# A change to a kernel

A Trainium2 kernel in raw Bass. Each change is traced through the code before it is run; then its result is given, and at the end why.

## The inputs

From the reference program:

~~~python
D_MODEL = 1024
BATCH = 1
SEQ = 256
DEPTH = 1
GRID_W = 64
CTX_LEN = 256
N_MIXERS = 2
N_HEADS = 16
HEAD_DIM = D_MODEL // N_HEADS
NA_MAX_ROWS = 8
NA_COLS = 16
POOL_SIZES = (2, 4, 8, 16)
N_POOL_GROUPS = len(POOL_SIZES)
POOL_GROUP_DIM = D_MODEL // N_POOL_GROUPS
N_EXPERTS = 32
TOP_K = 4
D_EXPERT = D_MODEL
SWIGLU_LIMIT = 7.0
SWIGLU_ALPHA = 1.702
RMS_EPS = 1e-6
N_ATTN_LAYERS = (DEPTH + N_MIXERS - 1) // N_MIXERS
N_POOL_LAYERS = DEPTH // N_MIXERS
kernel_name = 'hybrid_natten_pool_moe_dit'
_drawn_inputs = setup_inputs
def setup_inputs(seed: int = 0) -> dict:
    key = jax.random.key(seed)
    ks = jax.random.split(key, 20)
    f32 = jnp.float32
    D = D_MODEL
    nrm = lambda k, shape, s: jax.random.normal(k, shape, f32) * s
    return {
        'x': nrm(ks[0], (BATCH, SEQ, D), 1.0),
        'c': nrm(ks[1], (BATCH, D), 1.0),
        'ctx': nrm(ks[2], (BATCH, CTX_LEN, D), 1.0),
        'c_ctx': nrm(ks[3], (D,), 1.0),
        'ada_w': nrm(ks[4], (DEPTH, D, 6 * D), 0.5 * D ** -0.5),
        'ada_b': nrm(ks[5], (DEPTH, 6 * D), 0.02),
        'norm_g': 1.0 + nrm(ks[6], (DEPTH, 4, D), 0.05),
        'na_w_qkv': nrm(ks[7], (N_ATTN_LAYERS, D, 3 * D), D ** -0.5),
        'na_w_o': nrm(ks[8], (N_ATTN_LAYERS, D, D), D ** -0.5),
        'na_rpb': nrm(ks[9], (N_ATTN_LAYERS, N_HEADS, 2 * NA_MAX_ROWS - 1, 2 * NA_COLS - 1), 0.1),
        'pool_w': nrm(ks[10], (N_POOL_LAYERS, N_POOL_GROUPS, POOL_GROUP_DIM, POOL_GROUP_DIM), POOL_GROUP_DIM ** -0.5),
        'pool_b': nrm(ks[11], (N_POOL_LAYERS, N_POOL_GROUPS, POOL_GROUP_DIM), 0.02),
        'pool_scale': 1.0 + nrm(ks[12], (N_POOL_LAYERS, D), 0.1),
        'moe_w_router': nrm(ks[13], (DEPTH, D, N_EXPERTS), D ** -0.5),
        'moe_b_router': nrm(ks[14], (DEPTH, N_EXPERTS), 0.01),
        'moe_w_up': nrm(ks[15], (DEPTH, N_EXPERTS, D, 2 * D_EXPERT), D ** -0.5),
        'moe_b_up': nrm(ks[16], (DEPTH, N_EXPERTS, 2 * D_EXPERT), 0.02),
        'moe_w_down': nrm(ks[17], (DEPTH, N_EXPERTS, D_EXPERT, D), D_EXPERT ** -0.5),
        'moe_b_down': nrm(ks[18], (DEPTH, N_EXPERTS, D), 0.02),
    }
def setup_inputs(seed=0):
    import zlib
    import numpy as np
    out = dict(_drawn_inputs(seed))
    spreads = {}
    factors = {'na_rpb': 4.332, 'moe_b_up': 8.0, 'moe_b_down': 8.0, 'moe_b_router': 2.778}
    for name, (base, spread) in spreads.items():
        noise = np.random.default_rng([zlib.crc32(name.encode()), seed]).standard_normal(out[name].shape)
        drawn = base * np.exp(spread * noise) if base else spread * noise
        out[name] = __import__('jax').numpy.asarray(drawn.astype(out[name].dtype))
    for name, factor in factors.items():
        out[name] = (out[name] * factor).astype(out[name].dtype)
    return out
~~~

## The kernel

This version passes the check below. Parts that the changes do not touch are left out, as marked.

~~~python
from contextlib import ExitStack
import concourse.bass as bass
import numpy as np
from concourse import mybir
from concourse.alu_op_type import AluOpType as ALU
F32 = mybir.dt.float32
F32R = mybir.dt.float32r
BF16 = mybir.dt.bfloat16
I32 = mybir.dt.int32
ACT = mybir.ActivationFunctionType
AX = mybir.AxisListType
P = 128
D = 1024
TOK = 256
CTX = 256
KC = D // P
# ... lines 17 to 19 left out
E, TOPK = 32, 4
SLOTS = 64
TWICE = (6, 14, 22)
HALVES = (2, 4, 9, 11, 17, 19, 26, 28)
HALF_SLOTS = SLOTS // 2
SMALL_SHARE = TOK * TOPK * len(HALVES) // (E - 2)
MAX_EXTRA = SMALL_SHARE // (HALF_SLOTS + 1) + (TOK * TOPK - SMALL_SHARE) // (SLOTS + 1) + 1
# ... lines 27 to 35 left out
HALF = 512
# ... lines 37 to 51 left out
def build(nc, x, c, ctx_in, c_ctx, ada_w, ada_b, norm_g, w_qkv, w_o, rpb, w_router, b_router,
          w_up, b_up, w_down, b_down, out):
    with ExitStack() as st:
# ... lines 55 to 59 left out
        def sem(name):
            return st.enter_context(nc.semaphore(name))
        pair = [st.enter_context(nc.psum_tensor(f"pair{i}", [P, 2, HALF], F32)) for i in range(4)]
        bank = [pair[i // 2][:, i % 2, :] for i in range(8)]
# ... lines 64 to 66 left out
        tokens = sb("tokens", [P, 4, D])
        extra = sb("extra", [P, 3 * D])
# ... lines 69 to 81 left out
        h2 = q_mem[:, :].rearrange("p (t d) -> p t d", t=2)
        v_round = also("v_round", [P, 4 * D])
        v_mem = sb("v_mem", [P, 4 * D])
# ... lines 85 to 102 left out
        late_high = also("late_high", [P, 4 * D])
        late = sb("late", [P, 4 * D])
        for i in range(4):
            mod_high.append(also("mod_high", [P, D]) if i == 3 else late_high[:, D * i:D * i + D])
            mod.append(sb("mod", [P, D]) if i == 3 else late[:, D * i:D * i + D])
        gate1, shift2, scale2, gate2 = mod
        h_high = [m.rearrange("p (k t) -> p k t", k=2) for m in (mod_high[0], mod_high[1], mod_high[2], mod_high[3][:, :])]
        probs = [extra[:, 512 * i:512 * i + 512] for i in range(4)]
        mod_rows = [extra[:, 2048 + HALF * g:2048 + HALF * g + HALF] for g in range(2)]
        gain_high = late_high[:, 3 * D:4 * D]
        adab = sb("adab", [P, 2, HALF])
# ... lines 114 to 121 left out
        small = pT_mem[:, 0:12 * E].rearrange("p (i e) -> p i e", e=E)
        pick = pT_mem[:, 384:512].rearrange("p (t s) -> p t s", t=2)
# ... lines 124 to 127 left out
        ones = sb("ones", [P, P])
        before = sb("before", [P, P])
        pmod = sb("pmod", [P, 1])
        slot_no = sb("slot_no", [P, 2, SLOTS])
# ... lines 132 to 143 left out
        rstd = sb("rstd", [P, 8, 2])
# ... lines 145 to 150 left out
        xe = hT_mem[:, 0:HALF]
# ... lines 152 to 155 left out
        rank_e, gate_e2 = small[:, 6:8, :], small[:, 4:6, :]
# ... lines 157 to 165 left out
        bsel = tables[0:3 * E, 640:640 + SLOTS // 2].bitcast(BF16)
        gate_slot = sb("gate_slot", [P, 1])
        zeros = sb("zeros", [1, P + HALF], BF16)
# ... lines 169 to 192 left out
        consts = sem("consts")
        dve_step = sem("dve_step")
        adab_zero = sem("adab_zero")
        c_sig, c_silu, c_T, cond_ready = sem("c_sig"), sem("c_silu"), sem("c_T"), sem("cond_ready")
        rows_ready, bc_done = sem("rows_ready"), sem("bc_done")
        sums_done, v_zero, w_rounded = sem("sums_done"), sem("v_zero"), sem("w_rounded")
        ssq_ready, ms_ready, rstd_ready = sem("ssq_ready"), sem("ms_ready"), sem("rstd_ready")
        mod_ready, tr_done, tr_act = sem("mod_ready"), sem("tr_done"), sem("tr_act")
        proj_done, proj_act, proj_dve = sem("proj_done"), sem("proj_act"), sem("proj_dve")
        bias_ready, bias_used = sem("bias_ready"), sem("bias_used")
        s_done, max_ready, exp_ready = sem("s_done"), sem("max_ready"), sem("exp_ready")
        sum_inv, prob_ready, pT_done, pT_ready = sem("sum_inv"), sem("prob_ready"), sem("pT_done"), sem("pT_ready")
        o_done, o_ready = sem("o_done"), sem("o_ready")
        wo_done, x1_ready, h2_ready = sem("wo_done"), sem("x1_ready"), sem("h2_ready")
        in_rows, colsT_done, wr_ready, logit0_done, logit0_ready = sem("in_rows"), sem("colsT_done"), sem("wr_ready"), sem("logit0_done"), sem("logit0_ready")
        x1T_done, x1T_ready, logit_done = sem("x1T_done"), sem("x1T_ready"), sem("logit_done")
# ... lines 209 to 214 stand in the diff
        owner_ready, rT_done, rT_ready, tables_done = sem("owner_ready"), sem("rT_done"), sem("rT_ready"), sem("tables_done")
        tables_ready, rank_ready, bsel_ready, bup_split = sem("tables_ready"), sem("rank_ready"), sem("bsel_ready"), sem("bup_split")
        xe_ready, xeT_done = sem("xe_ready"), sem("xeT_done")
        pick_ready, comb_ready = sem("pick_ready"), sem("comb_ready")
        gather_done, xT_ready, combT_done, combT_ready = sem("gather_done"), sem("xT_ready"), sem("combT_done"), sem("combT_ready")
        glu_done, glu_ready, lin_ready = sem("glu_done"), sem("glu_ready"), sem("lin_ready")
        sig_ready, pre_ready, act_ready = sem("sig_ready"), sem("pre_ready"), sem("act_ready")
        aT_low, aT_high, aT_dve, aT_act = sem("aT_low"), sem("aT_high"), sem("aT_dve"), sem("aT_act")
        y_ready, y_split, slot_gates = sem("y_ready"), sem("y_split"), sem("slot_gates")
        lin_done, y_done = sem("lin_done"), sem("y_done")
        heavy_ready, heavy_counted, over_ready = sem("heavy_ready"), sem("heavy_counted"), sem("over_ready")
        part_done, acc_done = sem("part_done"), sem("acc_done")
        gated, fin_ready = sem("gated"), sem("fin_ready")
        def chunk_here(eng, n):
            twice = any(n % RING in chunks for chunks in ADA0_CHUNKS)
            eng.wait_ge(slot_in[n % RING], 16 * (n // RING + 1 + twice))
# ... lines 231 to 234 left out
        def tiles(b):
            rows = HALF_SLOTS if isinstance(b, int) and b < FIXED and PLACE_OF[b] in HALVES else SLOTS
            return P // rows, rows, D * rows // P
        def place_in_ring(q):
            return q - (q > OUTSIDE)
        def outside_columns(k, n):
            if k < 2:
                return hT_mem[:, 2048 + D * k + HALF * n:2048 + D * k + HALF * n + HALF]
            if k == 2:
                return bdown_mem[:, HALF * n:HALF * n + HALF]
            return hT_mem[:, HALF:2 * HALF] if n == 0 else v_mem[:, 3072:3584]
# ... lines 246 to 267 left out
        def step_columns(s):
            return slot_of(step_chunk(s)), slice(D * (s % 2), D * (s % 2) + D)
# ... lines 270 to 279 left out
        def two_rows(b):
            return by_row(q_mem[:, HALF * b:HALF * b + HALF])
# ... lines 282 to 287 left out
        def wpair(n, i):
            return ring[:, slot_of(n + i // 2), D * (i % 2):D * (i % 2) + D]
        def load_bias(eng, h):
            s = h % BIAS_SLOTS
            for half in range(2):
                first = (h * RPB_ROWS + 5 - half) * RPB_COLS + 15 - (GRID_W - 1)
                src = bass.AP(rpb.tensor, first, [[1, GRID_W], [RPB_COLS, BIAS_ROWS], [1, GRID_W]])
                dst = bias[64 * half:64 * half + 64, s, :]
# ... lines 296 to 308 left out
        def _(sp):
# ... lines 310 to 313 left out
            def source(n):
                if n in QQ:
                    return qkv_2k[QQ.index(n), :, :, 0:D]
                if n < VV:
                    return qkv_2k[n - KK, :, :, D:2 * D]
                if n < ADA1:
                    half, k4 = (n - VV) // 2, (n - VV) % 2
                    return qkv_4k[k4, :, :, 2 * D + HALF * half:2 * D + HALF * half + HALF]
# ... lines 322 to 326 left out
            def load_modulation(x, i):
                n = ADA0_CHUNKS[x][i]
                rows = ada_w[0].rearrange("(i k p) n -> i p k n", p=P, k=4)[i]
                for kind in range(2):
                    c0 = D * kind + TOK * x
# ... lines 332 to 370 left out
            def spread(g):
                sp.wait_ge(mod_rows_ready, g + 1)
                for j in range(4):
                    row = mod[2 * g + j // 2][:, HALF * (j % 2):HALF * (j % 2) + HALF]
# ... lines 375 to 380 left out
            def load_outside(pieces):
                rows = down_4k[0, 1].rearrange("p (k n) -> p k n", k=4)
                for k in pieces:
                    for n in range(1 if k < 3 else 2):
                        c = slice(HALF * n, HALF * n + HALF) if k == 3 else slice(0, D)
                        home = (hT_mem[:, 2048 + D * k:2048 + D * k + D] if k < 2 else bdown_mem if k == 2
# ... lines 387 to 405 left out
            load_chunk(0, 2, 0)
            spread(1)
            sp.wait_ge(s_done, DUOS)
            load_chunk(0, 3, 0)
            sp.wait_ge(bias_used, DUOS)
            load_chunk(0, 4, 0)
            for g in range(2):
                sp.wait_ge(in_mod[g], 256)
            sp.wait_ge(in_rows, 64)
            load_outside((2,))
            sp.wait_ge(bup_split, 1)
            sp.wait_ge(expert_in[0], 16)
            load_chunk(SECOND, 0, 1)
            for j in range(1, 3):
                sp.wait_ge(ring_free, ADA1 + 2 * j)
                sp.wait_ge(expert_in[j], 16)
# ... lines 422 to 428 stand in the diff
            sp.wait_ge(tables_ready, 1)
            for p in range(2, FIXED_PLACES):
                b = PLACE_OF.index(p)
                load_expert(sp.value_load(whose_i[0:1, b:b + 1], min_val=0, max_val=E - 1), p)
                if p == 2:
                    sp.wait_ge(outside_in, 5 * 16)
                    sp.wait_ge(ring_free, EXP + PER)
                    sp.dma_start(bdown, b_down[0]).then_inc(in_bdown, 16)
            last_block = number_of_blocks(sp)
            with sp.Fori(FIXED, last_block) as b:
                e = sp.value_load(whose_i[0:1, bass.ds(b, 1)], min_val=0, max_val=E - 1)
                for j in range(PER - 1):
                    sp.wait_ge(ring_free, b * PER + (EXP + PER * (FIXED_PLACES - FIXED - 1) + j + 1))
                    if j != UPS - 1:
                        load_chunk(e, j, FIXED_PLACES)
                        continue
                    for half, landed in enumerate((expert_in[j], last_up_in)):
                        n = slice(2 * D * half, 2 * D * half + 2 * D)
# ... lines 447 to 449 left out
                for half, landed in enumerate((expert_in[PER - 1], last_in)):
                    n = slice(2 * D * half, 2 * D * half + 2 * D)
                    rows = down_4k[bass.ds(e, 1), 1].rearrange("a p n -> (a p) n")
                    sp.dma_start(expert_chunk(FIXED_PLACES, PER - 1)[:, n], rows[:, n]).then_inc(landed, 16)
            for t in range(2):
                for i in range(2):
                    h = slice(HALF * i, HALF * i + HALF)
# ... lines 457 to 460 left out
        def _(pool):
            g = nc.gpsimd
            n = 0
            g.memset(ones[:, :], 1.0).then_inc(pool_step, 1)
# ... lines 465 to 467 left out
            g.iota(slot_no[:, :, :], [[0, 2], [1, SLOTS]], base=1, channel_multiplier=0,
# ... lines 469 to 480 left out
            g.affine_select(out=before[:, :], in_=ones[:, :], compare_op=ALU.is_gt, fill=0.0, base=0,
                            pattern=[[1, P]], channel_multiplier=-1).then_inc(consts, 1)
            def powers(k, cols):
                pool.wait_ge(ms_ready, k + 1)
                g.tensor_tensor(rstd[:, k, 0:cols], ms[:, k, 0:cols], neghalf[:, 0:1].to_broadcast([P, cols]),
                                ALU.pow).then_inc(rstd_ready, 1)
            pool.wait_ge(adab_zero, 1)
            b0 = ada_b[0][0:2 * D].rearrange("(s x j n) -> s j x n", s=2, x=4, j=2)
# ... lines 489 to 494 left out
            pool.wait_ge(rstd_ready, 1)
# ... lines 496 to 503 left out
            g.tensor_scalar(qcol[:, :], qcol[:, :], -float(WIN // 2), 0.0, ALU.add, ALU.max).then_inc(pool_step, 1)
            pool.wait_ge(pool_step, 6)
            g.tensor_scalar(qcol[:, :], qcol[:, :], float(GRID_W - WIN), 0.0, ALU.min, ALU.add).then_inc(pool_step, 1)
# ... lines 507 to 512 left out
            g.tensor_tensor(wmask[:, :], wtmp[:, 0, :], wtmp[:, 1, :], ALU.add).then_inc(pool_step, 1)
# ... lines 514 to 522 left out
            for g_, j, i in ((0, 0, 1), (0, 1, 1), (1, 0, 2), (1, 1, 2), (1, 2, 3), (1, 3, 3)):
                h = slice(HALF * (j % 2), HALF * (j % 2) + HALF)
                pool.dma_start(gain_rows[32 * j:32 * j + 32, g_, :],
                               norm_g[0][i:i + 1, h].to_broadcast([32, HALF])).then_inc(in_gain, 16)
            def mask_bias(h):
# ... lines 528 to 530 left out
                g.tensor_tensor(rows8, rows8, wmask[:, :].unsqueeze(1).to_broadcast([P, BIAS_ROWS, GRID_W]),
                                ALU.add).then_inc(bias_ready, 1)
# ... lines 533 to 546 left out
        def _(sc):
# ... lines 548 to 552 left out
            def squares(t):
                s.activation(kT_mem[:, D * t:D * t + D], tokens[:, t, :], ACT.Square,
# ... lines 555 to 580 left out
            s.activation(v_mem[:, :], ones[:, 0:1].to_broadcast([P, 4 * D]), ACT.Copy, scale=0.0).then_inc(v_zero, 1)
            sc.wait_ge(v_zero, 1)
            sc.dma_start(v_mem[0:1, :], ada_b[0][2 * D:6 * D].rearrange("(a n) -> a n", a=1)).then_inc(in_adab_rest, 16)
# ... lines 584 to 603 left out
            def take_projections(first):
                for i in range(first, first + (8 if first < 16 else 4), 2):
# ... lines 606 to 608 left out
                    else:
                        h = slice(HALF * ((i - 16) // 4), HALF * ((i - 16) // 4) + HALF)
# ... lines 611 to 643 left out
            def take_exp_gate(t):
                sc.wait_ge(exp_gate_in, t + 1)
                s.activation(small[:, 8 + t, :], small[:, t, :], ACT.Exp, bias=nmax[:, 0, t:t + 1]).then_inc(exp_gate, 1)
            def take_x1T(t, half):
                i = 2 * t + half
                sc.wait_ge(x1T_done, i + 1)
                s.activation(x1T[:, 4 * half:4 * half + 4, P * t:P * t + P], bank[i][:, :].rearrange("p (k t) -> p k t", k=4),
                             ACT.Copy).then_inc(x1T_ready, 1)
            def take_part_logit(t):
                sc.wait_ge(part_logit_done, t + 1)
                s.activation(part_logit[:, t, :], bank[4 + 2 * t][:, 0:P], ACT.Copy).then_inc(part_logit_ready, 1)
            sc.wait_ge(s_done, DUOS)
            sc.dma_start(x1, token_rows(x)).then_inc(in_res, 16)
            for t in range(2):
                if t == 1:
                    sc.wait_ge(ssq_ready, 7)
                for i in range(2):
                    if (t, i) != (1, 1):
                        sc.wait_ge(wo_done, 2 * t + i + 1)
                    else:
                        sc.wait_ge(ring_free, EXP)
                    s.activation(junk[:, HALF * i:HALF * i + HALF], bank[4 + 2 * t + i][:, :], ACT.Square,
                                 accum_out=ssq2[:, t, i:i + 1]).then_inc(ssq_ready, 1)
                if t == 1:
# ... lines 668 to 678 stand in the diff
            def take_xe(b):
                sc.wait_ge(gather_done, b + 1)
                s.activation(xe, bank[3][:, :], ACT.Copy).then_inc(xe_ready, 1)
            def take_xT(b):
                sc.wait_ge(xeT_done, b + 1)
                s.activation(xT, bank[3][:, :].rearrange("p (j s) -> p j s", j=4), ACT.Copy).then_inc(xT_ready, 1)
            take_xe(0)
            sc.wait_ge(gT_done, 1)
            s.activation(gT, bank[7][0:E, 0:TOK], ACT.Copy).then_inc(gT_ready, 1)
            take_xT(0)
            sc.wait_ge(rT_done, 1)
            s.activation(rT, bank[7][0:E, 0:TOK], ACT.Copy).then_inc(rT_ready, 1)
            def block_step(b, is_first=False, xT_first=True):
                sc.wait_ge(combT_done, b + 1)
                if not is_first:
                    sc.wait_ge(combT_ready, b)
# ... lines 695 to 726 left out
        def _(ve):
            d = nc.vector
            steps = [0]
            def step(ins):
                ins.then_inc(dve_step, 1)
                steps[0] += 1
                ve.wait_ge(dve_step, steps[0])
# ... lines 734 to 741 left out
            def make_turns():
# ... lines 743 to 747 left out
                while b <= FIXED:
# ... lines 749 to 752 left out
                    else:
                        while end <= FIXED and turns[PLACE_OF[end]] - end == turns[PLACE_OF[b]] - b:
                            end += 1
                        d.tensor_scalar(turn[:, b:end], block_no[:, b:end], float(turns[PLACE_OF[b]] - b), None, ALU.add)
                    b = end
                d.tensor_scalar(number[:, :], pmod[0:E, :], 1.0, None, ALU.add)
                d.tensor_scalar(last_one[:, :], pmod[0:E, :], float(SECOND), None, ALU.is_equal)
                step(d.tensor_scalar(middle[:, :], pmod[0:E, :], float(SECOND), None, ALU.is_lt))
                for p in TWICE:
                    b = PLACE_OF.index(p) + 1
                    d.memset(turn_rank[:, b:b + 1], -float(SLOTS))
                step(d.scalar_tensor_tensor(middle[:, :], pmod[0:E, :], 0.0, middle[:, :], ALU.is_gt, ALU.mult))
            make_turns()
            def mean_squares(k, src, cols):
                d.tensor_scalar(ms[:, k, 0:cols], src, 1.0 / D, EPS, ALU.mult, ALU.add).then_inc(ms_ready, 1)
# ... lines 768 to 770 left out
            def norm_tokens(part):
                ve.wait_ge(rstd_ready, part + 1)
                for t in range(2 * part, 2 * part + 2):
                    d.tensor_scalar(tokens[:, t, :], tokens[:, t, :], rstd[:, part, t % 2:t % 2 + 1], None,
                                    ALU.mult).then_inc(mod_ready, 1)
            def sum_rows(i):
# ... lines 777 to 780 left out
                if k == 0:
                    ve.wait_ge(in_adab_rest, 16)
                    at = 0 if n == ADA1 else 2 * D
                    so_far = v_mem[:, at:at + 2 * D]
# ... lines 785 to 787 left out
                d.scalar_tensor_tensor(wchunk(n), wchunk(n), condT[:, k, 0:1], so_far, ALU.mult, ALU.add).then_inc(sums_done, 1)
            def add_rows(x_):
                n = slice(P * x_, P * x_ + P)
                ve.wait_ge(ring_free, ADA0_FREED[x_])
                ve.wait_ge(in_adab, 64)
                d.tensor_tensor(adab[:, 0, n], bank[x_ % 2][:, n], adab[:, 0, n], ALU.add).then_inc(rows_ready, 1)
            def take_columns(x_):
                n = slice(P * x_, P * x_ + P)
# ... lines 796 to 800 left out
                for part in range(2):
                    d.scalar_tensor_tensor(scol[:, x_, :, part], cols[:, 2:4, part], 1.0, gains, ALU.add, ALU.mult).then_inc(cols_ready, 1)
                    d.tensor_copy(hcol[:, x_, :, part], cols[:, 0:2, part]).then_inc(cols_ready, 1)
                ve.wait_ge(cols_ready, 4 * x_ + 4)
            def modulate_even(part, chunks):
                for k in chunks:
                    h = hT[:, k, TOK * part:TOK * part + TOK]
                    d.tensor_scalar(h, h, scol[:, ada_row(k), ada_group(k), part:part + 1],
                                    hcol[:, ada_row(k), ada_group(k), part:part + 1], ALU.mult, ALU.add).then_inc(mod_dve, 1)
# ... lines 810 to 835 left out
            def take_projections(first):
                for i in range(first + 1, first + (8 if first < 16 else 4), 2):
# ... lines 838 to 840 left out
                    else:
                        h = slice(HALF * ((i - 16) // 4), HALF * ((i - 16) // 4) + HALF)
# ... lines 843 to 896 left out
            def make_mod_rows(g):
# ... lines 898 to 903 left out
                else:
                    ins = d.scalar_tensor_tensor(mod_rows[1], bank[7][:, :], one_more[:, 0:1], gain_rows[:, 1, :],
                                                 ALU.add, ALU.mult)
                ins.then_inc(mod_rows_ready, 1)
            def scores(m):
# ... lines 909 to 913 left out
                d.tensor_tensor(sl, sl, bias[:, b0:b0 + 2, 2 * GRID_W * (1 - t):2 * GRID_W * (1 - t) + 256], ALU.add).then_inc(bias_used, 1)
# ... lines 915 to 946 left out
            def scale_router():
# ... lines 948 to 952 left out
                d.tensor_scalar(ident4, slot_no[:, 0, 0:E], pmod[:, 0:1], 1.0, ALU.subtract, ALU.is_equal)
                d.tensor_reduce(wr_sum, wr_shift.rearrange("p k e -> p e k"), AX.X, ALU.add).then_inc(wr_ready, 1)
            ve.wait_ge(in_bup, 16)
            step(d.tensor_copy(bup_parts[0:E, :], bup))
            step(d.tensor_tensor(bup, bup, bup_parts[0:E, :], ALU.subtract))
            step(d.tensor_copy(bup_part, bup))
            step(d.tensor_tensor(bup, bup, bup_part, ALU.subtract))
            d.tensor_copy(bup_parts[E:2 * E, :], bup_part)
            d.tensor_copy(bup_parts[2 * E:3 * E, :], bup).then_inc(bup_split, 1)
            scale_router()
            logit, top, rest, gate_e, mask = (small[:, 2 * i:2 * i + 2, :] for i in (0, 1, 3, 4, 5))
            def choose(t):
                ve.wait_ge(logit_done, t + 1)
                ve.wait_ge(logit0_ready, 1)
                step(d.scalar_tensor_tensor(logit[:, t, :], bank[5 + 2 * t][:, 0:E], rstd[:, 3 + 2 * t, 0:1], logit0,
                                            ALU.mult, ALU.add))
                step(d.max(top[:, t, 0:8], logit[:, t, :]))
                d.tensor_scalar(nmax[:, 0, t:t + 1], top[:, t, 0:1], -1.0, None, ALU.mult).then_inc(exp_gate_in, 1)
# ... lines 971 to 976 stand in the diff
            for t in range(2):
                for i in range(2):
                    ve.wait_ge(ssq_ready, 5 + 3 * t + i)
                    h = slice(HALF * i, HALF * i + HALF)
                    d.tensor_tensor(tmp[:, t, h], bank[4 + 2 * t + i][:, :], gate1[:, h], ALU.mult).then_inc(mx_used, 1)
                step(d.tensor_tensor(ssq2[:, t, 0:1], ssq2[:, t, 0:1], ssq2[:, t, 1:2], ALU.add))
                mean_squares(2 + 2 * t, ssq2[:, t, 0:1], 1)
                ve.wait_ge(mx_used, 2 * t + 2)
                if t == 1:
                    ve.wait_ge(logit0_done, 1)
                    d.tensor_tensor(logit0, bank[3][:, 0:E], br[:, :], ALU.add).then_inc(logit0_ready, 1)
                ve.wait_ge(rstd_ready, 3 + 2 * t)
                d.scalar_tensor_tensor(x1[:, t, :], tmp[:, t, :], rstd[:, 2 + 2 * t, 0:1], x1[:, t, :],
                                       ALU.mult, ALU.add).then_inc(x1_ready, 1)
                if t == 1:
                    choose(0)
                ve.wait_ge(x1_ready, t + 1)
# ... lines 994 to 1007 stand in the diff
                ins.then_inc(pick_ready, 1)
            def make_comb(ranks, gates, b):
                for t in range(2):
                    ins = d.tensor_scalar(comb[:, t, :, :], slot_no[:, :, :], ranks[:, t, bass.ds(b, 1)],
                                          gates[:, t, bass.ds(b, 1)], ALU.is_equal, ALU.mult)
# ... lines 1013 to 1019 stand in the diff
                step(d.tensor_tensor(gate_e[:, t, :], gate_e[:, t, :], mask[:, t, :], ALU.mult))
                step(d.tensor_reduce(top[:, t, 10:11], gate_e[:, t, :], AX.X, ALU.add))
                step(d.reciprocal(top[:, t, 11:12], top[:, t, 10:11]))
                d.tensor_scalar(gate_e2[:, t, :], gate_e[:, t, :], top[:, t, 11:12], None, ALU.mult).then_inc(gates_ready, 1)
            ve.wait_ge(gates_ready, 2)
            ve.wait_ge(counts_done, 1)
            step(d.tensor_copy(count, bank[6][0:E, 0:1]))
            d.tensor_scalar(small_one, count, float(HALF_SLOTS), middle[:, 0:1], ALU.is_le, ALU.mult).then_inc(heavy_ready, 1)
            d.tensor_scalar(heavy, count, float(SLOTS), middle[:, 0:1], ALU.is_gt, ALU.mult).then_inc(heavy_ready, 1)
            make_comb(rank_e, gate_e2, 0)
            for i in range(3):
                ins = d.tensor_scalar(owner3[E * i:E * i + E, 0:1], pmod[E * i:E * i + E, 0:1], 0.0, None, ALU.is_equal)
            step(ins)
            make_bsel(0)
            ve.wait_ge(heavy_counted, 1)
            heavies_before, smalls_before, heavies, smalls = (bank[6][0:E, a:a + 1] for a in range(8, 12))
            step(d.tensor_scalar(middle_turn, heavies, number[:, 0:1], None, ALU.add))
# ... lines 1037 to 1040 left out
            d.scalar_tensor_tensor(small_lead, small_lead, float(E), middle_turn, ALU.add, ALU.subtract)
            step(d.scalar_tensor_tensor(heavy_lead, heavies_before, 2.0, middle_turn, ALU.add, ALU.subtract))
            step(d.scalar_tensor_tensor(chosen_turn, heavy_lead, heavy, middle_turn, ALU.mult, ALU.add))
            step(d.scalar_tensor_tensor(chosen_turn, small_lead, small_one, chosen_turn, ALU.mult, ALU.add))
            step(d.tensor_scalar(my_turn, chosen_turn, middle[:, 0:1], last_one[:, 0:1], ALU.mult, ALU.add))
# ... lines 1046 to 1048 left out
            step(d.scalar_tensor_tensor(done, twice, 1.0, at_half, ALU.add, ALU.add))
            step(d.scalar_tensor_tensor(left, done, -float(SLOTS), count, ALU.mult, ALU.add))
            step(d.tensor_scalar(more[:, 0:1], left, 0.0, None, ALU.is_gt))
            step(d.scalar_tensor_tensor(more[:, 1:2], left, float(SLOTS), more[:, 0:1], ALU.is_gt, ALU.add))
            step(d.scalar_tensor_tensor(more[:, 2:3], left, float(2 * SLOTS), more[:, 1:2], ALU.is_gt, ALU.add))
            d.scalar_tensor_tensor(over, left, float(3 * SLOTS), more[:, 2:3], ALU.is_gt, ALU.add).then_inc(over_ready, 1)
            step(d.tensor_scalar(owner_fixed, turn[:, :], my_turn, None, ALU.is_equal))
# ... lines 1056 to 1059 left out
            step(d.tensor_scalar(place, block_no[:, :], -float(FIXED + 1), first, ALU.add, ALU.subtract))
            step(d.tensor_scalar(inside, place, over, None, ALU.is_lt))
            step(d.scalar_tensor_tensor(owner_over, place, 0.0, inside, ALU.is_ge, ALU.mult))
            step(d.scalar_tensor_tensor(base_over, place, done, owner_over, ALU.add, ALU.mult))
            d.tensor_tensor(owner, owner_fixed, owner_over, ALU.add)
            step(d.scalar_tensor_tensor(base, base_over, -float(SLOTS), base_fixed, ALU.mult, ALU.add))
# ... lines 1066 to 1071 left out
            d.tensor_scalar(total_i[:, :], bank[6][0:1, 128:129], float(FIXED + 1), None, ALU.add)
# ... lines 1073 to 1076 left out
            def add_part(t, b, is_first=False, banks=(6, 7)):
                ve.wait_ge(part_done, b * 4 + (2 * t + 2))
                for n in range(2):
                    dst = acc[:, t, HALF * n:HALF * n + HALF]
                    if is_first:
                        d.tensor_copy(dst, bank[banks[n]][:, :]).then_inc(acc_done, 1 + (4 if (t, n) == (0, 0) else 0))
                    else:
                        d.tensor_tensor(dst, dst, bank[banks[n]][:, :], ALU.add).then_inc(acc_done, 1)
            def block_step(b, is_first=False, is_second=False):
                ve.wait_ge(gather_done, b + 1)
                make_pick(rank_col, b + 1)
# ... lines 1088 to 1103 left out
                d.scalar_tensor_tensor(act, lin, 1.0, glu, ALU.add, ALU.mult).then_inc(act_ready, 1)
# ... lines 1105 to 1126 left out
            def finish(t):
                ve.wait_ge(gated, t + 1)
                ve.wait_ge(rstd_ready, 7 + t)
                for i in range(2):
                    h = slice(HALF * i, HALF * i + HALF)
                    d.scalar_tensor_tensor(tmp[:, t, h], tmp[:, t, h], rstd[:, 6 + t, 0:1], x1[:, t, h],
                                           ALU.mult, ALU.add).then_inc(fin_ready, 1)
# ... lines 1134 to 1141 left out
        def _(pe):
            mm, tr = nc.tensor.matmul, nc.tensor.transpose
            def idle_products(dst, count):
                for _ in range(count):
                    mm(dst[:, 0:P], ident[:, :], ident[:, :], start=True, stop=True)
            pe.wait_ge(consts, 9)
            idle_products(bank[3], 10)
# ... lines 1149 to 1161 left out
            def ada_block(x_, halves=range(2)):
                for i in halves:
                    n = ADA0_CHUNKS[x_][i]
                    chunk_here(pe, n)
                    for k in range(4 * i, 4 * i + 4):
                        for j in range(4):
                            c0 = D * (j // 2) + TOK * (k % 4) + P * (j % 2)
                            last = mm(bank[x_ % 2][32 * j:32 * j + 32, P * x_:P * x_ + P], condT[:, k, :],
                                      wchunk(n)[:, c0:c0 + P], start=k == 0, stop=k == KC - 1)
                    last.then_inc(ring_free, 1)
            def turn_columns(x_):
                pe.wait_ge(rows_ready, x_ + 1)
                n = slice(P * x_, P * x_ + P)
                tr(bank[2 + x_ % 2][:, n], adab[:, 0, n], ident[:, :]).then_inc(rowsT_done, 1)
            def sum_partitions(n):
                for j in range(4):
                    last = mm(bank[7][32 * j:32 * j + 32, :], ones[:, 0:32], wchunk(n)[:, HALF * j:HALF * j + HALF],
# ... lines 1179 to 1187 left out
            idle_products(bank[3], 10)
# ... lines 1189 to 1199 left out
            def query_step(k, tiles=range(KC)):
                parts = parts_of(k)
                if k == 0:
                    pe.wait_ge(tr_act, 4)
                    for b in range(KC // 2):
                        mm(q_bank(b), zeros[:, 0:P], zeros[:, P:P + HALF], start=True, stop=False)
                for i in tiles:
                    for part, (w, h) in parts:
                        last = mm(q_bank(i // 2)[:, TOK * (i % 2):TOK * (i % 2) + TOK], w[:, P * i:P * i + P], h[:, 0:TOK],
# ... lines 1209 to 1213 left out
                    if k == KC - 1 and i % 2 == 1:
                        mm(q_bank(i // 2), zeros[:, 0:P], zeros[:, P:P + HALF], start=False, stop=True).then_inc(proj_done, 1)
# ... lines 1216 to 1234 left out
            for s in range(KC, 2 * KC):
                k = s % KC
                parts = parts_of(s)
                for i in range(8):
# ... lines 1239 to 1241 left out
                    for part, (w, h) in parts:
                        last = mm(bank[i][:, :], w[:, P * i:P * i + P], h,
# ... lines 1244 to 1250 left out
            def value_step(s):
                half, k2 = (s - 2 * KC) // 4, (s - 2 * KC) % 4
# ... lines 1253 to 1255 left out
                for k in (2 * k2, 2 * k2 + 1):
                    c = slice(HALF * (k % 2), HALF * (k % 2) + HALF)
                    for t in range(4):
                        i = 4 * half + t
                        if k == 0:
                            pe.wait_ge(proj_act if i % 2 == 0 else proj_dve, 2 + i // 2 + 1)
                        tok = slice(P * t, P * t + P)
                        h_up, h_low = h_high[k // 2][:, k % 2, tok], hT_low[:, k, tok]
                        for part, (w, h) in enumerate(((w_low, h_up), (w_up, h_up), (w_up, h_low))):
                            last = mm(bank[i][:, :], h, w[:, c], start=k == 0 and part == 0, stop=k == KC - 1 and part == 2)
# ... lines 1266 to 1271 left out
            def score(m):
# ... lines 1273 to 1275 left out
                for j in range(2):
                    p0 = HD * j
                    last = mm(pair[m % 2][:, j, :], qT[p0:p0 + HD, p, P * t:P * t + P], kT[p0:p0 + HD, p, :],
# ... lines 1279 to 1288 left out
            def mix(m):
# ... lines 1290 to 1293 left out
                for kc in range(4):
                    for j in range(2):
                        h = 2 * p + j
                        last = mm(bank[6][HD * j:HD * j + HD, P * t:P * t + P], v[:, kc, HD * h:HD * h + HD],
# ... lines 1298 to 1328 left out
            pe.wait_ge(mod_rows_ready, 2)
            for t in range(2):
                for i in range(2):
                    for k in range(KC):
                        if t == 0 and i == 0 and k % 2 == 0:
                            chunk_here(pe, WO + k // 2)
                        if t == 1 and i == 1 and k == 0:
                            pe.wait_ge(wr_ready, 1)
                        last = mm(bank[4 + 2 * t + i][:, :], oT[:, k, P * t:P * t + P],
                                  wpair(WO, k)[:, HALF * i:HALF * i + HALF], start=k == 0, stop=k == KC - 1)
                        if t == 1 and i == 1 and k % 2 == 1:
                            last.then_inc(ring_free, 1)
                    if (t, i) != (1, 1):
                        last.then_inc(wo_done, 1)
                    if (t, i) == (0, 1):
                        pe.wait_ge(in_rows, 64)
# ... lines 1345 to 1350 stand in the diff
                pe.wait_ge(x1_ready, t + 1)
                if t == 1:
                    pe.wait_ge(logit0_ready, 1)
                for i in range(2 * t, 2 * t + 2):
                    for j in range(4):
                        k = 4 * (i % 2) + j
                        last = tr(bank[i][:, P * j:P * j + P], x1[:, t, P * k:P * k + P], ident[:, :])
                    last.then_inc(x1T_done, 1)
                pe.wait_ge(mx_used, 2 * t + 2)
                if t == 1:
                    idle_products(bank[4], 2)
                for half in range(2):
                    pe.wait_ge(x1T_ready, 2 * t + half + 1)
                    for j in range(4):
                        k = 4 * half + j
# ... lines 1366 to 1382 stand in the diff
                for t in range(2):
                    for n in range(parts):
                        last = mm(bank[3][rows * n:rows * n + rows, 0:cols], pick[:, t, 0:rows], h2[:, t, cols * n:cols * n + cols],
                                  start=t == 0, stop=t == 1)
                        if (t, n) == (0, 0) and frees:
                            last.then_inc(ring_free, 1)
                last.then_inc(gather_done, 1)
            def transpose_xe(b):
                pe.wait_ge(xe_ready, b + 1)
                for j in range(KC // tiles(b)[0]):
# ... lines 1393 to 1399 stand in the diff
            pe.wait_ge(gates_ready, 2)
            for t in range(2):
                last = tr(bank[7][0:E, P * t:P * t + P], gate_e2[:, t, :], ident[:, :])
            last.then_inc(gT_done, 1)
            transpose_xe(0)
            pe.wait_ge(rank_ready, 1)
            pe.wait_ge(gT_ready, 1)
            for t in range(2):
                last = tr(bank[7][0:E, P * t:P * t + P], rank_e[:, t, :], ident[:, :])
            last.then_inc(rT_done, 1)
            pe.wait_ge(heavy_ready, 2)
            mm(bank[6][0:E, 8:10], before[0:E, 0:E], classes, start=True, stop=True)
            mm(bank[6][0:E, 10:12], ones[0:E, 0:E], classes, start=True, stop=True).then_inc(heavy_counted, 1)
            def count_extra():
                pe.wait_ge(over_ready, 1)
                mm(bank[6][0:E, 12:13], before[0:E, 0:E], over, start=True, stop=True).then_inc(first_done, 1)
            def make_tables():
                pe.wait_ge(owner_ready, 1)
                pe.wait_ge(rT_ready, 1)
                mm(bank[6][0:1, 64:64 + NCOL], pmod[0:E, 0:1], owner, start=True, stop=True)
                mm(bank[6][0:1, 128:129], over, ones[0:E, 0:1], start=True, stop=True)
                for t in range(2):
                    mm(bank[5][:, NCOL * t:NCOL * t + NCOL], rT[:, P * t:P * t + P], owner, start=True, stop=False)
                    mm(bank[5][:, NCOL * t:NCOL * t + NCOL], ones[0:E, :], base, start=False, stop=True)
                for t in range(2):
                    last = mm(bank[5][:, NCOL * (2 + t):NCOL * (3 + t)], gT[:, P * t:P * t + P], owner, start=True, stop=True)
                last.then_inc(tables_done, 1)
            def carry(t, banks):
                for n in range(2):
                    mm(bank[banks[n]][:, :], ident[:, :], acc[:, t, HALF * n:HALF * n + HALF], start=True, stop=False)
            def combine(t, b, banks=(6, 7), carried=False):
# ... lines 1431 to 1436 left out
                if has_biases:
                    pe.wait_ge(in_bdown, 16)
                    for n in range(2):
                        mm(bank[banks[n]][:, :], gT[:, P * t:P * t + P], bdown[:, HALF * n:HALF * n + HALF],
                           start=True, stop=False)
                opened = has_biases or carried
                for part in (y_high, y_low):
                    for n in range(2):
                        last = mm(bank[banks[n]][:, :], combT[64 * n:64 * n + 64, t, :], part[64 * n:64 * n + 64, :],
# ... lines 1446 to 1448 left out
            def nothing(start):
                return mm(bank[2][:, :], zeros[:, 0:P], zeros[:, P:P + HALF], start=start, stop=not start)
            def block_step(b, p, is_first=False, is_again=False, is_last=True):
                parts, rows, cols = tiles(b)
                def up_out(half, n):
                    out_ = bank[half][rows * n:rows * n + rows, 0:cols]
                    return out_ if parts == 2 else out_.rearrange("p (c j) -> p c j", j=2)
                def up_columns(w, half, n):
                    c0 = D * half + HALF * (n if parts == 2 else n // 2)
                    if parts == 2:
                        return w[:, c0:c0 + HALF]
                    return w[:, c0:c0 + HALF].rearrange("p (c u j) -> p u c j", u=2, j=2)[:, n % 2, :, :]
                def up(half, k):
                    w = expert_chunk(p, k // 2)[:, 2 * D * (k % 2):2 * D * (k % 2) + 2 * D]
                    per = KC // parts
                    r0 = rows * (k // per)
                    for n in range(parts):
                        last = mm(up_out(half, n), xT[:, k % per, r0:r0 + rows], up_columns(w, half, n),
                                  start=is_first and k == 0, stop=k == KC - 1)
                    return last
                def add_bias(half):
                    for n in range(parts):
                        ins = mm(up_out(half, n), bsel[:, 0:rows], up_columns(bup_parts, half, n),
                                 start=not is_first, stop=False)
                        if (half, n) == (0, 0) and not (is_first or is_again):
# ... lines 1474 to 1510 left out
                for t in range(2):
# ... lines 1512 to 1514 left out
                    for n in range(parts):
                        last = mm(bank[4][rows * n:rows * n + rows, P * t:P * t + P], comb[:, t, 0, 0:rows], ident[:, :],
# ... lines 1517 to 1527 left out
                gather(b + 1, frees=is_last)
                pe.wait_ge(act_ready, b + 1)
                for j in range(2):
                    last = tr(bank[5][:, P * j:P * j + P], act[:, j:HALF:4] if parts == 2 else act[:, j:2 * P:2], ident[:, :])
# ... lines 1532 to 1534 left out
                if parts == 2:
                    pe.wait_ge(slot_gates, b + 1)
                    for j in range(2):
                        last = tr(bank[4][:, P * j:P * j + P], act[:, 2 + j:HALF:4], ident[:, :])
# ... lines 1539 to 1545 left out
                for k in range(KC):
                    half, j = k // 4, k % 4
                    if j == 0:
                        chunk_arrived(UPS + half)
                    if k == KC - 2 and not is_fixed(b):
                        pe.wait_ge(last_in, b * 16 + 16 * (1 - FIXED))
                    outside = is_first and UPS + half == OUTSIDE
                    w = None if outside else expert_chunk(p, UPS + half)[:, D * j:D * j + D]
                    per = KC // parts
                    r0 = rows * (k // per)
                    for n in range(parts):
                        c0 = cols * n % HALF
                        last = mm(bank[2][rows * n:rows * n + rows, c0:c0 + cols], aT[:, k % per, r0:r0 + rows],
# ... lines 1559 to 1584 left out
def kernel(**inputs):
# ... lines 1586 to 1593 left out
    args.append(nc.dram_tensor("out_x", (1, TOK, D), F32, kind="ExternalOutput").ap())
# ... lines 1595 to 1597 left out
~~~

## The check

Each version is built for the chip and then run in the instruction-level simulator with its race detector on. The run must end, and the outputs must be finite and agree with the reference within bounds. A version can fail by a data race, a semaphore race, a deadlock, NaN or inf, wrong values, a read of memory that it has not written, or a refusal by the build. The simulator fills memory that was never written with NaN and refuses most reads of bytes that still belong to an earlier tile.

## Change 1, to the kernel above

~~~diff
--- before.py
+++ after.py
@@ -209,6 +209,7 @@
         part_logit_done, part_logit_ready = sem("part_logit_done"), sem("part_logit_ready")
         mx_used = sem("mx_used")
         exp_gate_in, exp_gate = sem("exp_gate_in"), sem("exp_gate")
+        rank0_done, pick0_ready = sem("rank0_done"), sem("pick0_ready")
         mask_ready, gates_ready, rank_done = sem("mask_ready"), sem("gates_ready"), sem("rank_done")
         gT_done, gT_ready = sem("gT_done"), sem("gT_ready")
         counts_done, blocks_ready, first_done = sem("counts_done"), sem("blocks_ready"), sem("first_done")
@@ -422,7 +423,7 @@
                 load_chunk(SECOND, j, 1)
             sp.wait_ge(part_logit_done, 2)
             load_outside((0, 1, 3))
-            sp.wait_ge(h2_ready, 2)
+            sp.wait_ge(h2_ready, 3)
             sp.wait_ge(expert_in[3], 16)
             load_chunk(SECOND, 3, 1)
             load_expert(SECOND, 1, range(4, PER))
@@ -668,11 +669,11 @@
                     for half in range(2):
                         take_x1T(0, half)
                     take_part_logit(0)
+                    for half in range(2):
+                        take_x1T(1, half)
                 sc.wait_ge(x1_ready, t + 1)
                 sc.wait_ge(ssq_ready, 6 + 3 * t)
                 s.activation(junk, x1[:, t, :], ACT.Square, accum_out=ssq3[:, t:t + 1]).then_inc(ssq_ready, 1)
-            for half in range(2):
-                take_x1T(1, half)
             take_part_logit(1)
             take_exp_gate(0)
             take_exp_gate(1)
@@ -971,6 +972,9 @@
                 step(d.memset(top[:, t, TOPK:8], NOT_A_LOGIT))
                 step(d.match_replace(rest[:, t, :], top[:, t, 0:8], logit[:, t, :], NOT_A_LOGIT))
                 d.tensor_tensor(mask[:, t, :], rest[:, t, :], logit[:, t, :], ALU.not_equal).then_inc(mask_ready, 1)
+            def finish_rows(t, h):
+                d.scalar_tensor_tensor(h2[:, t, h], h2[:, t, h], rstd[:, 3 + 2 * t, 0:1], shift2[:, h],
+                                       ALU.mult, ALU.add).then_inc(h2_ready, 1)
             ve.wait_ge(in_res, 16)
             ve.wait_ge(in_mod[0], 256)
             ve.wait_ge(in_mod[1], 256)
@@ -994,14 +998,24 @@
                 step(d.tensor_tensor(h2[:, t, :], x1[:, t, :], scale2[:, :], ALU.mult))
                 ve.wait_ge(ssq_ready, 7 + 3 * t)
                 mean_squares(3 + 2 * t, ssq3[:, t:t + 1], 1)
-                ve.wait_ge(rstd_ready, 4 + 2 * t)
-                d.scalar_tensor_tensor(h2[:, t, :], h2[:, t, :], rstd[:, 3 + 2 * t, 0:1], shift2[:, :],
-                                       ALU.mult, ALU.add).then_inc(h2_ready, 1)
+                if t == 0:
+                    ve.wait_ge(rstd_ready, 4)
+                    finish_rows(0, slice(0, D))
+            def rank_tokens(t):
+                return d.scalar_tensor_tensor(rank_e[:, t, :], bank[1 - t][:, E * t:E * t + E], 1.0, mask[:, t, :], ALU.add, ALU.mult)
+            def pick_first(t):
+                return d.tensor_scalar(pick[:, t, :], slot_no[:, 0, :], rank_e[:, t, 0:1], None, ALU.is_equal)
+            ve.wait_ge(rank0_done, 1)
+            step(rank_tokens(0))
+            pick_first(0).then_inc(pick0_ready, 1)
+            ve.wait_ge(rstd_ready, 6)
             choose(1)
+            finish_rows(1, slice(0, HALF))
             ve.wait_ge(rank_done, 1)
-            d.scalar_tensor_tensor(rank_e, bank[0][:, 0:2 * E].rearrange("p (t e) -> p t e", t=2), 1.0, mask, ALU.add,
-                                   ALU.mult).then_inc(rank_ready, 1)
+            rank_tokens(1).then_inc(rank_ready, 1)
             ve.wait_ge(rank_ready, 1)
+            pick_first(1).then_inc(pick_ready, 1)
+            finish_rows(1, slice(HALF, D))
             def make_pick(ranks, b):
                 for t in range(2):
                     ins = d.tensor_scalar(pick[:, t, :], slot_no[:, 0, :], ranks[:, t, bass.ds(b, 1)], None, ALU.is_equal)
@@ -1013,7 +1027,6 @@
                 ins.then_inc(comb_ready, 1)
             def make_bsel(b):
                 d.tensor_copy(bsel, owner3[:, bass.ds(b, 1)].to_broadcast([3 * E, SLOTS])).then_inc(bsel_ready, 1)
-            make_pick(rank_e, 0)
             for t in range(2):
                 ve.wait_ge(mask_ready, t + 1)
                 ve.wait_ge(exp_gate, t + 1)
@@ -1345,6 +1358,7 @@
                         tr(bank[7][:, 0:2 * KC], ada_rows[:, :], ident[0:2 * KC, 0:2 * KC]).then_inc(colsT_done, 1)
             pe.wait_ge(wr_ready, 2)
             mm(bank[3][:, 0:E], ones[:, :], wr_sum, start=True, stop=True).then_inc(logit0_done, 1)
+            mask = small[:, 10:12, :]
             for t in range(2):
                 if t == 1:
                     idle_products(bank[4], 2)
@@ -1366,17 +1380,26 @@
                         last = mm(bank[4 + 2 * t][32 * j:32 * j + 32, 0:P], wr2[:, k, :], x1T[:, k, P * t:P * t + P],
                                   start=half == 0, stop=half == 1)
                 last.then_inc(part_logit_done, 1)
+                if t == 1:
+                    pe.wait_ge(mask_ready, 1)
+                    mm(bank[1][:, 0:E], before[:, :], mask[:, 0, :], start=True, stop=True).then_inc(rank0_done, 1)
+                    mm(bank[0][:, E:2 * E], ones[:, :], mask[:, 0, :], start=True, stop=False)
                 pe.wait_ge(part_logit_ready, t + 1)
                 mm(bank[5 + 2 * t][:, 0:E], part_logit[:, t, :], ident4, start=True, stop=True).then_inc(logit_done, 1)
-            mask = small[:, 10:12, :]
-            pe.wait_ge(mask_ready, 1)
-            mm(bank[0][:, 0:E], before[:, :], mask[:, 0, :], start=True, stop=True)
-            mm(bank[0][:, E:2 * E], ones[:, :], mask[:, 0, :], start=True, stop=False)
-            idle_products(bank[4], 6)
+            def gather_first(t):
+                for n in range(2):
+                    pe.wait_ge(h2_ready, 1 if t == 0 else 2 + n)
+                    last = mm(bank[3][SLOTS * n:SLOTS * n + SLOTS, :], pick[:, t, :], h2[:, t, HALF * n:HALF * n + HALF],
+                              start=t == 0, stop=t == 1)
+                if t == 1:
+                    last.then_inc(gather_done, 1)
+            pe.wait_ge(pick0_ready, 1)
+            gather_first(0)
             pe.wait_ge(mask_ready, 2)
             mm(bank[0][:, E:2 * E], before[:, :], mask[:, 1, :], start=False, stop=True).then_inc(rank_done, 1)
             idle_products(bank[4], 3)
-            pe.wait_ge(h2_ready, 2)
+            pe.wait_ge(pick_ready, 1)
+            gather_first(1)
             def gather(b, frees=False):
                 parts, rows, cols = tiles(b)
                 pe.wait_ge(pick_ready, b + 1)
@@ -1393,7 +1416,6 @@
                     c0 = 2 * P * (j // 2) + j % 2
                     last = tr(bank[3][:, P * j:P * j + P], xe[:, c0:c0 + 2 * P - 1:2], ident[:, :])
                 last.then_inc(xeT_done, 1)
-            gather(0)
             for t in range(2):
                 last = mm(bank[6][0:E, 0:1], mask[:, t, :], ones[:, 0:1], start=t == 0, stop=t == 1)
             last.then_inc(counts_done, 1)
~~~

### Trace

1. The hunks in order.
- Hunk 1 adds the semaphores `rank0_done` and `pick0_ready`.
- Hunk 2 raises SP's wait on `h2_ready` from 2 to 3.
- Hunk 3 moves `take_x1T(1, half)` on ScalarE into the `if t == 1:` block, ahead of the Square of `x1[:, 1, :]`. It touches `x1T_done`, `x1T_ready`, banks 2 and 3.
- Hunk 4 defines `finish_rows(t, h)`, one increment of `h2_ready` per call.
- Hunk 5 splits ranking and picking by tile on VectorE: `rank_tokens(0)` reads bank 1, `rank_tokens(1)` reads bank 0, and tile 1 of `h2` is finished in two halves.
- Hunk 6 removes `make_pick(rank_e, 0)`.
- Hunk 7 moves the TensorE name `mask` upward.
- Hunk 8 moves the tile-0 rank matmul into bank 1 and inside the loop, and adds `gather_first` into bank 3.
- Hunk 9 removes `gather(0)`.

2. The count of `h2_ready`. `finish_rows(0, slice(0, D))` gives 1, `finish_rows(1, slice(0, HALF))` gives 2, `finish_rows(1, slice(HALF, D))` gives 3. SP's 3 therefore means all of `h2`, as 2 did before. `gather_first(0)` waits 1 for both n; `gather_first(1)` waits 2 for n=0 (columns 0:512) and 3 for n=1 (columns 512:1024). Each wait covers exactly the columns read. The removed `pe.wait_ge(h2_ready, 2)` served later `gather(b + 1)` calls, which now stand behind the wait for 3.

3. Does the ScalarE move close a cycle? At t=1 ScalarE takes the two bank Squares (`ssq_ready` 8, 9), then `take_x1T(0, ·)`, `take_part_logit(0)`, then `take_x1T(1, ·)` on `x1T_done` 3 and 4. TensorE gives those after `x1_ready` 2 and `logit0_ready` 1. VectorE raises both after `ssq_ready` 9 and `rstd_ready` 5, before `ve.wait_ge(ssq_ready, 10)`. The tenth increment, the last Square, is only delayed.

4. Does TensorE's new `pe.wait_ge(mask_ready, 1)` inside t=1 close a cycle? `choose(0)` needs `logit_done` 1, given at the end of trip t=0, and `rstd[:, 3]`, waited as `rstd_ready` 4. It runs before the wait on `ssq_ready` 10. VectorE then waits `rank0_done` 1, which needs `x1T_ready` 4 and `mask_ready` 1, both available. `choose(1)` needs `logit_done` 2, issued before `pe.wait_ge(pick0_ready, 1)`. `pick0_ready` precedes `choose(1)` on VectorE, `mask_ready` 2 gives `rank_done`, then `pick_ready` 1, `h2_ready` 3 and `gather_done` 1. The chain is acyclic.

5. Bank 1, write against the earlier reader. `take_x1T(0, 1)` reads bank 1 and raises `x1T_ready` to 2. TensorE passed `pe.wait_ge(x1T_ready, 2 * t + half + 1)` up to 4 before `mm(bank[1][:, 0:E], ...)`. Bank 0, read by `take_x1T(0, 0)`, is covered by the same wait. `rank_tokens(0)` reads `bank[1][:, 0:32]` after `rank0_done`. The next TensorE write to bank 1 is in `block_step`, behind `pick_ready` 1, which VectorE raises after `step(rank_tokens(0))`.

6. Bank 0 accumulation. The group opens with `start=True` on columns 32:64 and closes with `start=False` after `mask_ready` 2. Between them TensorE starts groups in bank 7 and bank 3 only; `idle_products(bank[4], 6)` is gone. The Trainium skill, "PSUM — Partial Sum Buffer", states that a first matmul clears the written-bits of its own bank only, so bank 0 keeps its partial sum. No engine reads bank 0 until `ve.wait_ge(rank_done, 1)`; `rank_tokens(1)` reads `bank[0][:, 32:64]`, the columns written. Moving tile 0 to bank 1 keeps its reader out of the open bank.

7. Bank 3 during `gather_first`. Earlier readers are VectorE's `logit0` add, closed by `pe.wait_ge(logit0_ready, 1)`, and `take_x1T(1, 1)`, closed by `x1T_ready` 4. For n=0 the output is partitions 0:64, for n=1 partitions 64:128, shape [64, 512] from `pick[:, t, :]` of [128, 64] and `h2` columns of [128, 512]. The two `start=True` matmuls touch different quadrants, so neither clears the other. Between t=0 and t=1 TensorE writes bank 0 and bank 4 only. `take_xe(0)` waits `gather_done` 1. Is this the same as `gather(0)`? `tiles(0)` gives (2, 64, 512) when `PLACE_OF[0]` is not in `HALVES`; the definition of `PLACE_OF` is left out, but SP's loop fills places from 2 upward and block 0 uses column 0 of `rank_e`. `frees` defaulted to False, so `ring_free` loses nothing.

8. VectorE same-engine reads. The Trainium skill, "VectorE: DVE Perf Modes", warns that a read after a write on the same engine needs a semaphore.
- `rank_tokens(0)` reads `mask[:, 0, :]`: ordered through `mask_ready` 1, TensorE, `rank0_done`.
- `pick_first(0)` reads `rank_e[:, 0, 0:1]` after `step`.
- `rank_tokens(1)` reads `mask[:, 1, :]`: through `mask_ready` 2 and `rank_done`.
- `pick_first(1)` follows `ve.wait_ge(rank_ready, 1)`.
- `finish_rows(1, ·)` reads `h2[:, 1, :]` from a `step`, and `rstd[:, 5, 0:1]` after `ve.wait_ge(rstd_ready, 6)`. That wait also stands before `choose(1)`, which reads the same `rstd`. The two halves are disjoint.

9. Semaphores that now cover less. `rank_ready` is raised by `rank_tokens(1)` alone, and TensorE transposes both tiles of `rank_e` after it. Tile 0 completed under `step` earlier on VectorE, so the increment covers it. `pick_ready` 1 comes from `pick_first(1)`, one increment in place of the removed `make_pick(rank_e, 0)`, so `pe.wait_ge(pick_ready, b + 1)` keeps its numbering. `make_pick(rank_col, 1)` overwrites `pick` after `gather_done` 1, raised by the last of the four matmuls, and matmuls complete in program order.

10. Earlier writes into `pT_mem`. `rank_e` is `small[:, 6:8, :]` and `rest` is `small[:, 2*3:2*3+2, :]`, also rows 6:8: the two alias. Before the change `rank_e` was written after both `choose` calls. Now `rank_tokens(0)` writes row 6, which is `rest[:, 0, :]`, last read by the `not_equal` of `choose(0)`; that instruction raises `mask_ready` 1, which precedes `rank0_done`. `choose(1)` writes `rest[:, 1, :]`, row 7, and leaves row 6 intact; `rank_tokens(1)` overwrites row 7 behind `mask_ready` 2. `pick` is columns 384:512, beyond `small`. Whether `x1T`, `part_logit`, `wr2` or `ident4` share those columns is in lines left out. Of these, `part_logit` and `ident4` are still in use when `pick_first(0)` writes; the printed lines show no overlap.

11. The ScalarE neighbours. The moved copies write `x1T` columns 128:256 and read banks 2 and 3 after `x1T_done` 3 and 4. The Square keeps `x1_ready` 2 and `ssq_ready` 9, which orders its write of `junk`. It now follows the copies; the definitions of `junk` and `x1T` are left out. The completion of the tile-1 Square is awaited by VectorE at 10. Bank 2 is read while TensorE writes bank 3, a different bank.

12. Legality. `rank_tokens` takes one PSUM input and one SBUF input, [128, 32] each. The new matmuls write fp32 of at most 512 columns. Two semaphores are added; the total cannot be formed from the printed lines.

13. Weighing. No cycle, miscount or unordered access follows from the printed lines. The riskiest new access is the early write of `rank_e[:, 0, :]` over `rest[:, 0, :]`, closed by `pe.wait_ge(mask_ready, 1)` followed by `ve.wait_ge(rank0_done, 1)`. Next is the early write to bank 3, closed by `x1T_ready` 4. The remaining risk is an alias in unprinted lines or the semaphore supply. The version is expected to pass.

Verdict before the run: it passes the check (chance of passing: 82 in 100).

### Result

The version passed the check. It also gave the right result on a Trainium2 chip.

## Why change 1 passed

A near version failed with a data race:

~~~text
PsumBankConflict: PSUM bank conflict (core 0): DVE READ(pair0) and the earlier PE WRITE(pair0) both use PSUM bank 0, partitions 0-31, and nothing orders them: the earlier instruction is PE instruction #1139 and engine DVE is only synchronized with PE instructions through #1138.
Prior Instruction I-4454 :  PE Matmult out=[dt.float32@pair0_set+32:[[1024, 128], [1, 32]]] in=[dt.float32@pT_mem_set+320:[[1024, 128], [1, 32]], dt.float32@ones_set:[[128, 128], [1, 128]]] start_tensor_calc=True stop_tensor_calc=False tile_size=(128, 128) tile_position=(0, 0) 
[cut]
~~~

From that version to this one:

~~~diff
--- before.py
+++ after.py
@@ -1003,5 +1003,5 @@
                     finish_rows(0, slice(0, D))
             def rank_tokens(t):
-                return d.scalar_tensor_tensor(rank_e[:, t, :], bank[0][:, E * t:E * t + E], 1.0, mask[:, t, :], ALU.add, ALU.mult)
+                return d.scalar_tensor_tensor(rank_e[:, t, :], bank[1 - t][:, E * t:E * t + E], 1.0, mask[:, t, :], ALU.add, ALU.mult)
             def pick_first(t):
                 return d.tensor_scalar(pick[:, t, :], slot_no[:, 0, :], rank_e[:, t, 0:1], None, ALU.is_equal)
@@ -1383,5 +1383,5 @@
                 if t == 1:
                     pe.wait_ge(mask_ready, 1)
-                    mm(bank[0][:, 0:E], before[:, :], mask[:, 0, :], start=True, stop=True).then_inc(rank0_done, 1)
+                    mm(bank[1][:, 0:E], before[:, :], mask[:, 0, :], start=True, stop=True).then_inc(rank0_done, 1)
                     mm(bank[0][:, E:2 * E], ones[:, :], mask[:, 0, :], start=True, stop=False)
                 pe.wait_ge(part_logit_ready, t + 1)
~~~

The change lets VectorE rank tile 0 early: `rank_tokens(0)` waits only on `rank0_done`, while TensorE goes straight on to `mm(bank[0][:, E:2 * E], ones[:, :], mask[:, 0, :], start=True, stop=False)`, which raises no semaphore. It holds because the tile-0 rank goes to `bank[1][:, 0:E]` and is read through `bank[1 - t]`, so at t=0 VectorE reads a bank that TensorE has finished with. Bank 0 is read only after `rank_done`.

The near version kept that rank in `bank[0][:, 0:E]`. Its message names I-4454, a matmul into `pair0_set+32` from `pT_mem_set+320` and `ones_set` with `start_tensor_calc=True stop_tensor_calc=False`. Offset 320 is row 10 of `small` (10 × 32), `mask[:, 0, :]`, so this is the `ones` matmul. VectorE was synchronized through #1138, one short of #1139, which fits `rank0_done` on the matmul just before. The reader's line is cut, but between VectorE's waits on `rank0_done` and `rank_done` only `rank_tokens(0)` reads bank 0, and the repair moves exactly that read.

The columns are disjoint, 0:32 against 32:64, but the rule goes by bank. The message says so, and the Trainium skill, "PSUM — Partial Sum Buffer", agrees: two engines on one bank and quadrant at once raise a collision error, disjoint columns included. The kernel before the change had both writes in bank 0, protected by its single read after `rank_done`. The near version on a chip: not run.

The trace in hindsight. Steps 5 and 6 decided it: bank 1 is ordered by `x1T_ready` 4 and `rank0_done`, and "Moving tile 0 to bank 1 keeps its reader out of the open bank" names the access on which the near version failed. One detail of step 3 is false: VectorE raises `logit0_ready` before its wait on `rstd_ready` 5, so only `x1_ready` 2 comes after both; the chain is shorter than stated and the step's conclusion stands. No other step is found false. Step 13 ranked the alias of `rank_e` with `rest` first and left this bank split out of its ranking. Steps 5, 7, 10, 11 and 12 rested in part on left-out lines: `PLACE_OF`, the homes of `part_logit`, `ident4`, `junk` and `x1T`, parts of the body of `block_step`, and the semaphore total. The pass settles these for the check's inputs: the build accepted the two semaphores and the race detector reported no overlap.

To carry over. When a change moves a PSUM read earlier onto a new semaphore, list the matmuls issued after the one that raises it and check that none writes the same bank and quadrant, even at other columns, before the read is known to be done.
